# A change to a kernel

A Trainium2 kernel in Tile for eight cores. Each change is traced through the code before it is run; then its result is given, and at the end why.

## The inputs

From the reference program:

~~~python
D_MODEL = 1024
BATCH = 1
SEQ = 256
DEPTH = 2
GRID_W = 64
CTX_LEN = 256
D_A = 1024
CONV_W = 3
B_HEADS = 16
B_HEAD = 64
D_B = B_HEADS * B_HEAD
R_W = 64
R_A = 64
R_G = 128
GN_EPS = 64e-5
C_HEADS = 16
C_KV = 4
C_GROUP = C_HEADS // C_KV
HEAD_DIM = 64
WINDOW = 128
ATT_BLOCK = 128
ATT_SCALE = HEAD_DIM ** -0.5
ROPE_THETA = 10000.0
NEG_INF = -1e30
D_FF = 2816
NORM_EPS = 1e-6
N_BRANCH = 3
IN_SPLITS = (D_A, D_A, D_A, 3 * D_B, 2 * R_W, 2 * R_A, R_G,
             C_HEADS * HEAD_DIM, C_KV * HEAD_DIM, C_KV * HEAD_DIM, N_BRANCH * D_MODEL)
N_IN = sum(IN_SPLITS)
kernel_name = "hybrid_conv_rwkv7_swa_diffusion_trunk"
_drawn_inputs = setup_float32
def setup_float32(seed: int = 0) -> dict:
    key = jax.random.key(0)
    ks = iter(jax.random.split(key, 40))
    f = jnp.float32
    L = DEPTH
    def nrm(shape, scale):
        return jax.random.normal(next(ks), shape, f) * scale
    def gain(shape):
        return 1.0 + nrm(shape, 0.05)
    return {
        'x': nrm((BATCH, SEQ, D_MODEL), 1.0),
        'c': nrm((BATCH, D_MODEL), 1.0),
        'ctx': nrm((BATCH, CTX_LEN, D_MODEL), 1.0),
        'c_ctx': nrm((D_MODEL,), 1.0),
        'ada_w': nrm((L, D_MODEL, 6 * D_MODEL), 0.5 * D_MODEL ** -0.5),
        'ada_b': nrm((L, 6 * D_MODEL), 0.02),
        'norm1_g': gain((L, D_MODEL)),
        'w_in': nrm((L, D_MODEL, N_IN), D_MODEL ** -0.5),
        'conv_a_w': nrm((L, CONV_W, D_A), CONV_W ** -0.5),
        'a_out_w': nrm((L, D_A, D_MODEL), D_A ** -0.5),
        'rwkv_mu': jax.random.uniform(next(ks), (L, 2, 3 * D_B), f, 0.0, 0.4),
        'rwkv_w0': jax.random.uniform(next(ks), (L, 2, D_B), f, -6.0, -1.0),
        'rwkv_w2': nrm((L, 2, R_W, D_B), 0.5 * R_W ** -0.5),
        'rwkv_a0': nrm((L, 2, D_B), 0.1),
        'rwkv_a2': nrm((L, 2, R_A, D_B), R_A ** -0.5),
        'rwkv_g2': nrm((L, R_G, D_B), R_G ** -0.5),
        'rwkv_k_k': 0.85 + nrm((L, D_B), 0.05),
        'rwkv_k_a': gain((L, D_B)),
        'rwkv_r_k': nrm((L, B_HEADS, B_HEAD), 0.1),
        'rwkv_ln_g': gain((L, D_B)),
        'rwkv_ln_b': nrm((L, D_B), 0.02),
        'rwkv_out_w': nrm((L, D_B, D_MODEL), D_B ** -0.5),
        'attn_sink': nrm((L, C_HEADS), 0.5),
        'attn_out_w': nrm((L, C_HEADS * HEAD_DIM, D_MODEL), (C_HEADS * HEAD_DIM) ** -0.5),
        'w_o': nrm((L, D_MODEL, D_MODEL), D_MODEL ** -0.5),
        'norm2_g': gain((L, D_MODEL)),
        'ffn_up': nrm((L, D_MODEL, 2 * D_FF), D_MODEL ** -0.5),
        'ffn_conv': nrm((L, CONV_W, 2 * D_FF), CONV_W ** -0.5),
        'ffn_down': nrm((L, D_FF, D_MODEL), D_FF ** -0.5),
        'final_norm_g': gain((D_MODEL,)),
    }
def setup_float32(seed=0):
    import zlib
    import numpy as np
    out = dict(_drawn_inputs(seed))
    spreads = {}
    factors = {'rwkv_w2': 8.0,
     'rwkv_a0': 8.0,
     'rwkv_k_k': 4.118,
     'rwkv_k_a': 4.099,
     'rwkv_ln_g': 8.0,
     'rwkv_ln_b': 8.0,
     'attn_sink': 64.0,
     'norm2_g': 2.758}
    for name, (base, spread) in spreads.items():
        noise = np.random.default_rng([zlib.crc32(name.encode()), seed]).standard_normal(out[name].shape)
        drawn = base * np.exp(spread * noise) if base else spread * noise
        out[name] = __import__('jax').numpy.asarray(drawn.astype(out[name].dtype))
    for name, factor in factors.items():
        out[name] = (out[name] * factor).astype(out[name].dtype)
    return out
def setup_inputs():
    return {k: jnp.asarray(v).astype(jnp.bfloat16) for k, v in setup_float32(0).items()}
~~~

## The kernel

This version passes the check below. Parts that the changes do not touch are left out, as marked.

~~~python
import numpy as np
import ml_dtypes
import concourse.bass as bass
from concourse import mybir
from concourse.kernels.custom_comms.mesh import tile_mesh_allgather_device, tile_mesh_alltoall_device
A = mybir.AluOpType
F = mybir.ActivationFunctionType
BF = mybir.dt.bfloat16
F32 = mybir.dt.float32
C8 = ("core_a", "core_b", "hbm")
RG = [list(range(8))]
KAP = float(np.exp(-0.5) * 0.5)
NT = 256
# ... lines 14 to 25 left out
def _consts():
# ... lines 27 to 93 left out
    rope = np.concatenate([np.cos(ang), np.sin(ang)], 1).astype(np.float32)
    return (early, packed), cols, rope
def kernel(tc, ins, outs):
    nc = tc.nc
    V, S, G, T = nc.vector, nc.scalar, nc.gpsimd, nc.tensor
# ... lines 99 to 112 left out
    live = []
# ... lines 114 to 130 left out
class _Body:
    def __init__(self, tc, nc, ins, out, P, W, PS, packed, ccols, rope_np):
        self.tc, self.nc, self.ins, self.out = tc, nc, ins, out
# ... lines 134 to 140 left out
    def wt(self, shape, tag, dt=BF, bufs=2):
        self.uid += 1
        return self.W.tile(list(shape), dt, name=f"{tag}_{self.uid}", tag=tag, bufs=bufs)
    def ps(self, shape, tag="mm", dt=F32):
        self.uid += 1
        bufs = {"mm": 3, "rk": 5}[tag]
        return self.PS.tile(list(shape), dt, name=f"ps_{tag}_{self.uid}", tag=tag, bufs=bufs)
    def c(self, name):
        o, n = self.ccols[name]
        return self.cst[:, o:o + n]
    def evac(self, o, i, scale=None):
        nc = self.nc
        self.evn ^= 1
        if self.evn:
            if scale is None:
                nc.scalar.activation(o, i, F.Copy)
            else:
                nc.scalar.activation(o, i, F.Copy, scale=scale)
        else:
            if scale is None:
                nc.vector.tensor_copy(o, i)
            else:
                nc.vector.tensor_scalar(out=o, in0=i, scalar1=scale, scalar2=None, op0=A.mult)
    def mmk(self, o, pairs):
        n = len(pairs)
        for i, (l, r) in enumerate(pairs):
            self.nc.tensor.matmul(o, l, r, start=(i == 0), stop=(i == n - 1))
    def setup(self):
        nc, ins = self.nc, self.ins
        sy, sc, G = nc.sync, nc.scalar, nc.gpsimd
        V, S, T = nc.vector, nc.scalar, nc.tensor
        pid = sy.partition_id()
        self.pid = pid
        ce_d = nc.inline_tensor(self.packed[0], name="cearly")
        cst_d = nc.inline_tensor(self.packed[1], name="cpack")
        rope_d = nc.inline_tensor(self.rope_np, name="rope")
        ne = self.packed[0].shape[1]
        self.cst = self.pt([128, ne + self.packed[1].shape[1]], BF, "cst")
        self.rope = self.pt([128, 512], F32, "rope")
        rA = self.pt([44, 128], BF, "rowsA")
        rows = self.pt([96, 128], BF, "rowsB")
        V.memset(rows[:], 0.0)
        def prow(eng, r0, src, t=None):
            t = rows if t is None else t
            eng.dma_start(out=t[r0:r0 + src.shape[0], 0:src.shape[-1]], in_=src)
# ... lines 186 to 225 stand in the diff
        cth = self.pt([128, 16], F32, "cth")
        S.activation(cth[:], cps[:, 0:16], F.Tanh, scale=0.5)
        ch2 = self.pt([128, 16], F32, "ch2")
        V.tensor_scalar(out=ch2[:], in0=cps[:, 0:16], scalar1=0.5, scalar2=None, op0=A.mult)
        self.sc = self.pt([128, 2, 8], BF, "scb")
        V.scalar_tensor_tensor(out=self.sc[:].rearrange("p v k -> p (v k)"), in0=cth[:], scalar=1.0, in1=ch2[:], op0=A.add, op1=A.mult)
        self.PA = self.pt([128, 28], F32, "PA")
        V.tensor_copy(self.PA[:], cps[:, 16:44])
# ... lines 234 to 241 left out
        G.memset(self.ones_f[:], 1.0)
    def params(self):
        nc = self.nc
        V, T = nc.vector, nc.tensor
        pps = self.ps([128, 96], "rk", BF)
        T.transpose(pps[:], self.rows[:], self.c("ident")[0:96, 0:96])
        pt = self.PT
        V.tensor_copy(pt[:], pps[:])
        V.tensor_scalar(out=self.dvA[:], in0=pt[:, 18:26], scalar1=0.5, scalar2=None, op0=A.mult)
        V.tensor_scalar(out=self.dvK[:, 0, :], in0=pt[:, 28:30], scalar1=0.5, scalar2=None, op0=A.mult)
        V.tensor_scalar(out=self.dvK[:, 1, :], in0=pt[:, 28:30], scalar1=-0.5, scalar2=1.0, op0=A.mult, op1=A.add)
        V.tensor_scalar(out=self.dvG[:], in0=pt[:, 30:36], scalar1=0.5, scalar2=None, op0=A.mult)
        m = pt[:, 6:18].rearrange("p (l j e) -> p l j e", l=2, j=2)
        V.tensor_tensor(out=self.dvM[:], in0=m[:, :, 0, :], in1=m[:, :, 1, :], op=A.add)
        V.tensor_scalar(out=self.dvM[:], in0=self.dvM[:], scalar1=-1.0, scalar2=1.0, op0=A.mult, op1=A.add)
    def col(self, name, l, j=0):
        pt = self.PT
        i = {"w0": lambda: self.dvA[:, 2 * l + j:2 * l + j + 1], "a0": lambda: self.dvA[:, 4 + 2 * l + j:5 + 2 * l + j],
             "ka": lambda: self.dvK[:, 0, l:l + 1], "ka1": lambda: self.dvK[:, 1, l:l + 1],
             "rk": lambda: self.dvG[:, l:l + 1], "lng": lambda: self.dvG[:, 2 + l:3 + l], "lnb": lambda: self.dvG[:, 4 + l:5 + l],
             "kk": lambda: pt[:, 26 + l:27 + l],
             "n0": lambda: self.PA[:, 8 * l:8 + 8 * l], "n1": lambda: pt[:, 36 + 8 * l:44 + 8 * l],
             "adab": lambda: self.PA[:, 16 + 6 * l:22 + 6 * l], "fng": lambda: pt[:, 88:96],
             "conv": lambda: pt[:, 3 * l + j:3 * l + j + 1]}[name]
        return i()
    def load_ada(self, l, ms):
        wa = self.ins["ada_w"][l].rearrange("(k p) c -> p k c", p=128)
        for m in ms:
            if m % 2 == 0:
                self._ada_t = self.wt([128, 2, 8, 128], "gx", BF, 6)
            t = self._ada_t[:, m % 2]
            self.nc.sync.dma_start(out=t, in_=wa[:, :, bass.ds(self.pid * 128 + 1024 * m, 128)])
            self.ada[l][m] = t
    def load_w(self, l, part):
        nc, ins = self.nc, self.ins
        sy = nc.sync
        pid = self.pid
        kvh = pid // 2
        w = self.w[l]
        wi = ins["w_in"][l].rearrange("(k p) c -> p k c", p=128)
        def ld(nm, src, n, tag=None):
# ... lines 283 to 323 left out
    def build_diags(self, l, names, eng):
        ident = self.c("ident")
# ... lines 326 to 341 left out
        for nm in names:
# ... lines 343 to 348 left out
    def ada_stage(self, l, ms):
        nc = self.nc
        T, V = nc.tensor, nc.vector
        n = len(ms)
        m0 = ms[0]
        ap = self.ps([128, 2 * n], "rk")
        for i, m in enumerate(ms):
            for k in range(8):
                T.matmul(ap[:, 2 * i:2 * i + 2], self.ada[l][m][:, k, :], self.sc[:, :, k], start=(k == 0), stop=(k == 7))
        mine = self.pt([128, n, 2], F32, f"mmine{l}{m0}_")
        V.tensor_tensor(out=mine[:], in0=ap[:].rearrange("p (m v) -> p m v", v=2),
                        in1=self.col("adab", l)[:, m0:m0 + n].unsqueeze(2).to_broadcast([128, n, 2]), op=A.add)
        mods = self.pt([128, 8, n, 2], F32, f"mods{l}{m0}_")
        tile_mesh_allgather_device(self.tc, mods[:], mine[:], "R p m v -> S p R m v", replica_groups=RG)
        if not hasattr(self, "mod"):
            self.mod = {(a, b): {} for a in range(2) for b in "cl"}
        for v, s in ((0, "l"), (1, "c")):
            d = self.mod[(l, s)]
            for i, m in enumerate(ms):
                j = m // 3
                if l == 1 and s == "c" and j == 1:
                    continue
                if m % 3 == 0:
                    d[f"sh{j}"] = mods[:, :, i, v]
                elif m % 3 == 1:
                    gs = self.pt([128, 8], F32, f"gs{l}{s}{j}_")
                    V.scalar_tensor_tensor(out=gs[:], in0=mods[:, :, i, v], scalar=1.0, in1=self.col(f"n{j}", l), op0=A.add, op1=A.mult)
                    d[f"gs{j}"] = gs
                else:
                    if j == 0:
                        gh = self.pt([128, 8], F32, f"gh{l}{s}_")
                        V.tensor_scalar(out=gh[:], in0=mods[:, :, i, v], scalar1=0.5, scalar2=None, op0=A.mult)
                        d["g0"] = gh[:]
                    else:
                        d["g1"] = mods[:, :, i, v]
    def rsq(self, x, n, mul, eps, dt=BF, pn=128):
        V = self.nc.vector
        v = self.wt([pn, n], f"rqv{n}", F32, 3)
        V.tensor_scalar(out=v[:], in0=x, scalar1=mul, scalar2=eps, op0=A.mult, op1=A.add)
        I32 = mybir.dt.int32
        y = self.wt([pn, n], f"rqy{n}", F32, 6)
        V.tensor_scalar(out=y[:].bitcast(I32), in0=v[:].bitcast(I32), scalar1=-0.5, scalar2=float(0x5f3759df), op0=A.mult, op1=A.add)
# ... lines 391 to 398 left out
    def head_rsq(self, sq, eps, tag="mm"):
        T = self.nc.tensor
        p = self.ps([128, 4], "rk")
        for t in range(2):
            T.matmul(p[:, 2 * t:2 * t + 2], sq[:, t * 128:(t + 1) * 128], self.c("bone2"), start=True, stop=True)
        y = self.rsq(p[:], 4, eps[0], eps[1])
        o = self.ps([128, NT], tag)
        for t in range(2):
            for hh in range(2):
                T.matmul(o[hh * 64:hh * 64 + 64, t * 128:(t + 1) * 128], y[:, 2 * t + hh:2 * t + hh + 1].to_broadcast([128, 64]), self.c("ident"), start=True, stop=True)
        return o
    def norm_first(self, s):
        nc = self.nc
# ... lines 412 to 422 stand in the diff
        tp = []
        for k in range(0, 8, 4):
            p = self.ps([128, 4, 256], "mm" if s == "c" else "rk", BF)
            for kk in range(4):
                for t in range(2):
                    T.transpose(p[:, kk, t * 128:(t + 1) * 128], xn[:, t, (k + kk) * 128:(k + kk + 1) * 128], ident)
            tp.append(p)
        return tp
    def res_first(self, s):
        nc = self.nc
        po = self.ps([128, 8, 32], "rk", BF)
        for k in range(8):
            nc.tensor.transpose(po[:, k, :], self.xo[s][:, k * 128:(k + 1) * 128], self.c("ident")[0:32, 0:32])
        xf = self.wt([128, 8, 32], f"xr{s}", F32, 2)
        nc.vector.tensor_copy(xf[:], po[:])
        self.xres = getattr(self, "xres", {})
        self.xres[s] = xf
    def mod_first(self, s, tp):
        nc = self.nc
        m = self.mod[(0, s)]
        h = self.wt([128, 8, NT], "h", BF, 2)
        self.hl = getattr(self, "hl", {})
        for k in range(8):
            i = tp[k // 4][:, k % 4, :]
            if k % 2 == 0:
                nc.vector.tensor_scalar(out=h[:, k, :], in0=i, scalar1=m["gs0"][:, k:k + 1], scalar2=m["sh0"][:, k:k + 1], op0=A.mult, op1=A.add)
            else:
                nc.scalar.activation(h[:, k, :], i, F.Identity, scale=m["gs0"][:, k:k + 1], bias=m["sh0"][:, k:k + 1])
        return [h[:, k, :] for k in range(8)]
    def sumsq_rstd(self, x2, dt):
        nc = self.nc
        sq = self.wt([128, 8, 32], "s", BF, 11)
        nc.scalar.activation(sq[:], x2[:], F.Square)
        pc = self.ps([32, 1], "mm")
        self.mmk(pc[:], [(sq[:, k, :], self.c("ones")[:, 0:1]) for k in range(8)])
        return self.rsq(pc[:], 1, 1.0 / 1024, 1e-6, dt, 32)
    def norm_mod(self, l, s, j, hs):
        nc = self.nc
        V, S, T, G = nc.vector, nc.scalar, nc.tensor, nc.gpsimd
        m = self.mod[(l, s)]
        x2 = self.xres[s]
        y = self.sumsq_rstd(x2, BF)
        bc = lambda c: c.unsqueeze(2).to_broadcast([128, 8, 32])
        xg = self.wt([128, 8, 32], "sf", F32, 3)
        G.tensor_tensor(out=xg[:], in0=x2[:], in1=bc(m[f"gs{j}"][:]), op=A.mult)
        yield
        p = self.ps([128, 32], "mm")
        T.matmul(p[:], y[:, 0:1].to_broadcast([32, 128]), self.c("ident")[0:32, 0:32], start=True, stop=True)
        hx = self.wt([128, 8, 32], "sf", F32, 3)
        V.tensor_tensor(out=hx[:], in0=xg[:], in1=p[:].unsqueeze(1).to_broadcast([128, 8, 32]), op=A.mult)
        ho = self.wt([128, 8, 32], "s", BF, 11)
        V.tensor_tensor(out=ho[:], in0=hx[:], in1=bc(m[f"sh{j}"]), op=A.add)
        h = self.wt([128, 8, NT], "h", BF, 2)
        tile_mesh_allgather_device(self.tc, h[:], ho[:].rearrange("p k t -> p (k t)"), "R p f -> S p R f", replica_groups=RG, stream=s)
        hv = h[:].rearrange("p r (k t) -> p r k t", k=8)
        hs[s] = [hv[:, :, k, :] for k in range(8)]
        yield
    def proj(self, w, h, c0=0, cn=128):
        p = self.ps([cn, NT], "mm")
        self.mmk(p[:], [(w[:, k, c0:c0 + cn], h[k]) for k in range(8)])
        return p
    def tconv(self, dg, j0, x, w=128, tag="mm"):
        T = self.nc.tensor
# ... lines 486 to 490 left out
    def rwkv_prep(self, l, s, H, full, R):
        nc = self.nc
        V, S, T, G = nc.vector, nc.scalar, nc.tensor, nc.gpsimd
# ... lines 494 to 519 left out
        for d in range(2):
            wp2 = self.ps([128, NT], "mm")
            T.matmul(wp2[:], w["a2"][d * 64:d * 64 + 64, :], al[d * 64:d * 64 + 64, :], start=True, stop=True)
            t2 = self.wt([128, NT], f"tha{d}", BF, 1)
# ... lines 524 to 526 left out
        rs = self.head_rsq(sq, (1.0, 1e-12))
        xr = self.wt([128, NT], "s", BF, 11)
# ... lines 529 to 531 left out
        V.scalar_tensor_tensor(out=kk[:], in0=k[:], scalar=self.col("kk", l), in1=rs[:], op0=A.mult, op1=A.mult)
        yield
        E = []
        for d in range(2):
# ... lines 536 to 547 left out
            pm = self.wt([128, 2], f"pm{d}", F32)
# ... lines 549 to 568 left out
        for d in range(2):
            E1, E2, pe, pm, o = E[d]
            AR = self.wt([128, 2, 2, 128], f"AR{d}")
            BK = self.wt([128, 2, 2, 128], f"BK{d}")
# ... lines 573 to 585 left out
            V.tensor_tensor(out=R[d]["BK"][:, :, 1, :], in0=r3(kd), in1=E[d][1][:], op=A.mult)
# ... lines 587 to 594 left out
        vt = self.wt([128, 2, 128], "vt", BF, 2)
        V.tensor_copy(vt[:], vtp[:])
        R["vt"] = vt
        yield
        if full:
            ks = self.wt([128, NT], "s", BF, 11)
            G.tensor_tensor(out=ks[:], in0=kds[0][:], in1=kds[1][:], op=A.add)
            bs = self.wt([128, NT], "s", BF, 11)
            V.scalar_tensor_tensor(out=bs[:], in0=ks[:], scalar=self.col("rk", l), in1=r[:], op0=A.mult, op1=A.mult)
            bp = self.ps([128, NT], "mm")
            T.matmul(bp[:], self.c("bones"), bs[:], start=True, stop=True)
            bon = self.wt([128, NT], "bon")
            V.tensor_tensor(out=bon[:], in0=bp[:], in1=v[:], op=A.mult)
            R["bon"] = bon
            yield
    def rwkv_g(self, l, s, h, out):
# ... lines 611 to 613 left out
        nc.scalar.activation(gt[:], self.proj(w["lora"], h, 256)[:], F.Tanh, scale=0.5)
# ... lines 615 to 618 left out
        nc.scalar.activation(g[:], gp[:], F.Copy)
        out[s] = g
        yield
    def rwkv_inv(self, sets, out):
        nc = self.nc
        V, S, T, G = nc.vector, nc.scalar, nc.tensor, nc.gpsimd
        ident = self.c("ident")
        Q = {}
        for s, d, R in sets:
            AR, BK = R[d]["AR"], R[d]["BK"]
            X = self.wt([128, 4, 4, 128], f"X{d}", BF, 2)
            for c in range(2):
                for hh in range(2):
                    q = c * 2 + hh
                    hs = slice(hh * 64, hh * 64 + 64)
                    px = self.ps([128, 512], "rk")
                    ar = AR[hs, c].rearrange("p a t -> p (a t)")
                    T.matmul(px[:, 0:256], BK[hs, c, 0, :], ar, start=True, stop=True)
                    T.matmul(px[:, 256:512], BK[hs, c, 1, :], ar, start=True, stop=True)
                    mk = self.c(f"m4_{d}").rearrange("p (a t) -> p a t", a=2)
                    V.tensor_tensor(out=X[:, 0:2, q, :], in0=px[:, 0:256].rearrange("p (a t) -> p a t", a=2), in1=mk, op=A.mult)
                    S.activation(X[:, 2:4, q, :], px[:, 256:512].rearrange("p (a t) -> p a t", a=2), F.Copy)
                    G.tensor_tensor(out=X[:, 2:4, q, :], in0=X[:, 2:4, q, :], in1=mk, op=A.mult)
                yield
            Tm = self.wt([128, 4, 128], f"T{d}", BF, 2)
            TT = self.wt([128, 4, 128], f"TT{d}", BF, 2)
            idb = ident.unsqueeze(1).to_broadcast([128, 4, 128])
            V.tensor_tensor(out=X[:, 0], in0=X[:, 0], in1=idb, op=A.add)
            V.tensor_tensor(out=TT[:], in0=X[:, 0], in1=self.c(f"m1_{d}").unsqueeze(1).to_broadcast([128, 4, 128]), op=A.mult)
            ptt = self.ps([128, 4, 128], "rk", BF)
            for q in range(4):
                T.transpose(ptt[:, q, :], TT[:, q, :], ident)
# ... lines 651 to 656 stand in the diff
            last = b == LEVELS[-1]
            n = 64 // b
            for s, d, R in sets:
                D = Q[(s, d)]
                X, Tm, TT = D["X"], D["Tm"], D["TT"]
                Wz = self.wt([128, 4, 128], "wz", BF, 6)
                G.tensor_copy(Wz[:], idb)
                pw = self.ps([128, 4, n, b], "rk")
                tsel = sel(Tm[:], b, d == 1)
                for q in range(4):
                    T.matmul(pw[:, q], X[:, 0, q, :], tsel[:, q], start=True, stop=True)
                wsel = sel(Wz[:], b, d == 1)
                mw = self.c(f"mw_{d}_{b}").rearrange("p (n b) -> p n b", b=b)
                V.tensor_tensor(out=wsel, in0=pw[:], in1=mw.unsqueeze(1).to_broadcast([128, 4, n, b]), op=A.mult)
                D["wz"], D["wsel"], D["tsel"] = Wz, wsel, tsel
                yield
            for s, d, R in sets:
                D = Q[(s, d)]
                Tm, TT, Wz, wsel, tsel = D["Tm"], D["TT"], D["wz"], D["wsel"], D["tsel"]
                if not last:
                    pt = self.ps([128, 4, n, b], "rk")
                    for q in range(4):
                        T.matmul(pt[:, q], TT[:, q, :], wsel[:, q], start=True, stop=True)
                ptt = self.ps([128, 4, n, b], "rk")
                ttsel = sel(TT[:], b, d == 0)
                for q in range(4):
                    T.matmul(ptt[:, q], Wz[:, q, :], ttsel[:, q], start=True, stop=True)
# ... lines 684 to 780 stand in the diff
        nc = self.nc
        V, S, T = nc.vector, nc.scalar, nc.tensor
        w = self.w[l]
        o = 0 if s == "c" else NT
        if s == "c":
            self.kT = self.wt([128, 512], "kT", BF, 1)
            self.vA = self.wt([128, 4, 64], "vA", BF, 2)
        kT, vA = self.kT, self.vA
        p = self.proj(w["kv"], h)
        x = self.wt([128, NT], "s", BF, 11)
        S.activation(x[:], p[:], F.Copy)
# ... lines 792 to 796 left out
        else:
            t = self.wt([128, NT], "s", BF, 11)
            V.tensor_tensor(out=t[:], in0=pd[:], in1=self.rope[:, 0:NT], op=A.mult)
            pr = self.ps([128, NT], "mm")
            T.matmul(pr[:], self.c("dperm"), x[:], start=True, stop=True)
            t2 = self.wt([128, NT], "s", BF, 11)
            V.tensor_tensor(out=t2[:], in0=pr[:], in1=self.rope[:, NT:2 * NT], op=A.mult)
            V.tensor_tensor(out=kT[:, NT:2 * NT], in0=t[:], in1=t2[:], op=A.add)
        yield
        pv = self.ps([128, 2, 128], "mm", BF)
        for t in range(2):
            T.transpose(pv[:, t, :], x[:, t * 128:(t + 1) * 128], self.c("ident"))
        V.tensor_copy(vA[:, o // 128:o // 128 + 2, :], pv[:, :, 64:128])
        yield
    def rope_apply(self, p, dst, scale):
        nc = self.nc
        V, S, T = nc.vector, nc.scalar, nc.tensor
        x = self.wt([128, NT], "s", BF, 11)
        S.activation(x[:], p[:], F.Copy, scale=scale)
        pr = self.ps([128, NT], "mm")
        T.matmul(pr[:], self.c("perm"), x[:], start=True, stop=True)
        t = self.wt([128, NT], "s", BF, 11)
        V.tensor_tensor(out=t[:], in0=x[:], in1=self.rope[:, 0:NT], op=A.mult)
        t2 = self.wt([128, NT], "s", BF, 11)
        V.tensor_tensor(out=t2[:], in0=pr[:], in1=self.rope[:, NT:2 * NT], op=A.mult)
        V.tensor_tensor(out=dst, in0=t[:], in1=t2[:], op=A.add)
    def attn(self, l, s, h, ec):
        nc = self.nc
        V, S, T = nc.vector, nc.scalar, nc.tensor
        w = self.w[l]
        ident = self.c("ident")
# ... lines 828 to 830 left out
        if s == "c":
            S.activation(q[:], p[:], F.Copy, scale=0.125)
# ... lines 833 to 838 left out
        def unit(t, hh):
            hs = slice(hh * 64, hh * 64 + 64)
            p = self.ps([128, 512], "mm")
            pn = p[:, 0:nk * 128]
            if s == "c":
                T.matmul(pn, q[hs, t * 128:(t + 1) * 128], kT[hs, 0:256], start=True, stop=True)
            else:
                T.matmul(pn, q[hs, t * 128:(t + 1) * 128], kT[hs, :], start=True, stop=False)
                mk = 3 if t == 0 else 2
                T.matmul(p[:, mk * 128:(mk + 1) * 128], ident, self.c(f"am{t}"), start=False, stop=True)
            st = self.wt([128, 6], "st", F32, 8)
            sk = w["sink"][:, hh:hh + 1]
# ... lines 851 to 857 stand in the diff
            V.tensor_tensor(out=st[:, 4:5], in0=st[:, 2:3], in1=st[:, 3:4], op=A.add)
            V.reciprocal(st[:, 5:6], st[:, 4:5])
            yield
            pT = self.ps([128, 4, 128], "mm", BF)
            for k in range(nk):
                T.transpose(pT[:, k, :], e[:, k, :], ident)
            eT = self.wt([128, 4, 128], "eT", BF, 2)
            S.activation(eT[:, 0:nk, :], pT[:, 0:nk, :], F.Copy)
            yield
            po = self.ps([128, 64], "mm")
            self.mmk(po[:], [(eT[:, k, :], vA[:, k, :]) for k in range(nk)])
            V.tensor_scalar(out=obs[t][:, hh, :], in0=po[:], scalar1=st[:, 5:6], scalar2=None, op0=A.mult)
            yield
            if hh == 1:
                pt = self.ps([128, 128], "mm", BF)
                T.transpose(pt[:], obs[t][:].rearrange("p a b -> p (a b)"), ident)
                V.tensor_copy(yt[:, t * 128:(t + 1) * 128], pt[:])
                yield
        us = [unit(t, hh) for t in range(2) for hh in range(2)]
        yield from _weave((us[0], 1, 0), (us[1], 1, 2), (us[2], 1, 4), (us[3], 1, 6))
        ec[s] = self.gather(yt[:], "ec", s)
        yield
    def conv_branch(self, l, s, h, ea):
        nc = self.nc
        V, S, T = nc.vector, nc.scalar, nc.tensor
        w = self.w[l]
        ac = self.wt([128, NT], "s", BF, 11)
        S.activation(ac[:], self.proj(w["cc"], h)[:], F.Copy)
        yield
        z = self.wt([128, NT], "s", BF, 11)
        V.tensor_tensor(out=z[:], in0=self.proj(w["cx"], h)[:], in1=ac[:], op=A.mult)
        yield
        ab = self.wt([128, NT], "s", BF, 11)
        S.activation(ab[:], self.proj(w["cb"], h)[:], F.Copy)
# ... lines 892 to 894 left out
        V.tensor_tensor(out=y[:], in0=p[:], in1=ab[:], op=A.mult)
        ea[s] = self.gather(y[:], "ea", s)
        yield
    def gates(self, l, s, h, out):
        r = out[s] = []
        for nm in ("ga", "gb", "gc"):
            t = self.wt([128, NT], f"{nm}t{s}", BF, 1)
            self.nc.scalar.activation(t[:], self.proj(self.w[l][nm], h)[:], F.Tanh, scale=0.5)
            r.append(t)
            yield
    def gather(self, mine, tag, s, bufs=2):
        e = self.wt([128, 8, NT], "gx", BF, 6)
        tile_mesh_allgather_device(self.tc, e[:], mine, "R p f -> S p R f", replica_groups=RG, stream=s)
        return e
    def merge(self, l, s, gts, eas, ebs, ecs):
        nc = self.nc
        V, S, T = nc.vector, nc.scalar, nc.tensor
# ... lines 912 to 914 left out
        for nm, e, g in (("oa", ea, gt[0]), ("oc", ec, gt[2]), ("ob", eb, gt[1])):
# ... lines 916 to 922 left out
        V.tensor_tensor(out=m1[:], in0=ts[0][:], in1=ts[1][:], op=A.add)
        m2 = self.wt([128, NT], "s", BF, 11)
        V.tensor_tensor(out=m2[:], in0=m1[:], in1=ts[2][:], op=A.add)
# ... lines 926 to 929 left out
        for m in range(8):
            self.mmk(p[:, m, :], [(w["wo"][:, k, m * 128:(m + 1) * 128], em[:, k, :]) for k in range(8)])
        self.resid(s, p, self.mod[(l, s)]["g0"])
        yield
    def resid(self, s, p, g):
        V = self.nc.vector
        t = self.wt([128, 8, 32], "sf", F32, 3)
        V.tensor_tensor(out=t[:], in0=p[:], in1=g.unsqueeze(2).to_broadcast([128, 8, 32]), op=A.mult)
        x2 = self.wt([128, 8, 32], f"xr{s}", F32, 2)
        V.tensor_tensor(out=x2[:], in0=t[:], in1=self.xres[s][:], op=A.add)
        self.xres[s] = x2
    def ffn(self, l, s, hs):
        nc = self.nc
        V, S, T = nc.vector, nc.scalar, nc.tensor
# ... lines 944 to 946 left out
        h = hs[s]
        for i, n in enumerate((128, 128, 96)):
            us = []
            for half, nm in enumerate(("fg", "fv")):
                u = self.wt([n, NT], "s", BF, 11)
                self.evac(u[:], self.proj(w[nm], h, i * 128, n)[:])
                us.append(u)
                yield
            pg = self.tconv(dg, i * 3, us[0], n)
            th = self.wt([n, NT], "s", BF, 11)
            S.activation(th[:], pg[:], F.Tanh, scale=0.5)
            sg = self.wt([n, NT], "s", BF, 11)
            V.scalar_tensor_tensor(out=sg[:], in0=th[:], scalar=1.0, in1=pg[:], op0=A.add, op1=A.mult)
# ... lines 960 to 962 left out
            acts.append((a, n))
            yield
        pd = self.wt([128, 8, 8, 32], "gx", BF, 6)
        for m in range(0, 8, 2):
            p = self.ps([128, 2, NT], "mm")
            for j in range(2):
                self.mmk(p[:, j, :], [(w["fd"][0:n, i, (m + j) * 128:(m + j + 1) * 128], a[:]) for i, (a, n) in enumerate(acts)])
            self.evac(pd[:, :, m:m + 2, :], p[:].rearrange("p m (r t) -> p r m t", r=8), 0.5)
            yield
        rd = self.wt([128, 8, NT], "gx", BF, 6)
# ... lines 973 to 975 left out
        self.mmk(p[:].rearrange("p k t -> p (k t)"), [(self.c("ident"), rd[:, k, :]) for k in range(8)])
        self.resid(s, p, self.mod[(l, s)]["g1"])
        yield
    def final(self):
        nc = self.nc
        V, S, T = nc.vector, nc.scalar, nc.tensor
        ident = self.c("ident")
        x2 = self.xres["l"]
        y = self.sumsq_rstd(x2, F32)
        xs = self.wt([128, 8, 32], "s", BF, 11)
        V.tensor_tensor(out=xs[:], in0=x2[:], in1=self.col("fng", 0).unsqueeze(2).to_broadcast([128, 8, 32]), op=A.mult)
# ... lines 987 to 993 stand in the diff
        e = self.wt([32, 8, 1024], "wwo", BF, 1)
        tile_mesh_allgather_device(self.tc, e[:], o[:], "R p f -> S p R f", replica_groups=RG, stream="l")
        nc.sync.dma_start(out=self.out[0].rearrange("(r p) f -> p r f", p=32), in_=e[:])
    def chain(self, st, R, DD, Sst, last):
        for i in range(2):
            for d in range(2):
                cs = (0, 1) if d == 0 else (1, 0)
                if st == "c" and i == 0:
                    Sst[(st, d, cs[0])] = None
                if i == 0:
                    nx = (st, cs[1])
                elif st == "c":
# ... lines 1006 to 1012 stand in the diff
    def stream(self, l, s, h, E, full):
        R, DD, Sst = E["R"], E["DD"], E["Sst"]
        yield from self.rwkv_prep(l, s, h, full, R[s])
        E["prep_" + s] = True
        inv = self.rwkv_inv([(s, d, R[s]) for d in range(2)], DD)
        if full:
            fill = _seq(self.conv_branch(l, s, h[s], E["ea"]), self.att_kv(l, s, h[s]),
                        _weave(self.attn(l, s, h[s], E["ec"]), self.gates(l, s, h[s], E["gt"])), self.rwkv_g(l, s, h[s], E["g"]))
# ... lines 1021 to 1026 stand in the diff
        if not full:
            return
        Ds = [DD[(s, d)] for d in range(2)]
        Ss = [{c: Sst[(s, d, c)] for c in range(2)} for d in range(2)]
        yield from self.rwkv_out(l, s, R[s], Ds, Ss, E["g"], E["eb"])
        yield from self.merge(l, s, E["gt"], E["ea"], E["eb"], E["ec"])
        yield from self.norm_mod(l, s, 1, E["h2"])
        yield from self.ffn(l, s, E["h2"])
    def run(self):
# ... lines 1036 to 1044 stand in the diff
            h[s] = self.mod_first(s, tps[s])
            self.res_first(s)
        self.build_diags(0, ("ffn",), nc.gpsimd)
        E0, E1 = self.layer_env(), self.layer_env()
        h1 = {}
        def prog(s):
            yield from self.stream(0, s, h, E0, True)
            if s == "c":
                self.ada_stage(1, range(6))
                self.build_diags(1, ("mu", "conv"), nc.gpsimd)
            else:
                self.load_w(1, 1)
                self.load_w(1, 2)
            yield from self.norm_mod(1, s, 0, h1)
            if s == "l":
                self.load_w(1, 3)
                self.build_diags(1, ("ffn",), nc.gpsimd)
            yield from self.stream(1, s, h1, E1, s == "l")
        def extra():
            for _ in range(60):
                yield
            self.ada_stage(0, (2, 3, 4, 5))
            for _ in range(20):
                yield
            self.load_w(1, 0)
            self.load_ada(1, range(6))
        _drain(_weave(prog("c"), (prog("l"), 1, 20), extra()))
        self.final()
~~~

## The check

Each version is built for the chip and then run in the instruction-level simulator with its race detector on. The run must end, and the outputs must be finite and agree with the reference within bounds. A version can fail by a data race, a semaphore race, a deadlock, NaN or inf, wrong values, a read of memory that it has not written, or a refusal by the build. The simulator fills memory that was never written with NaN and refuses most reads of bytes that still belong to an earlier tile. Tile gives a tile its slot at its first write; tiles of one tag take their slots in the order in which the code first writes them, while other ready work may be reordered; a deadlock over slots is found when the kernel is built.

## Change 1, to the kernel above

~~~diff
--- before.py
+++ after.py
@@ -186,40 +186,46 @@
         xt, xo = {}, {}
         for s in "cl":
             xt[s] = self.wt([128, 2, 1024], "gx", BF, 6)
-            xo[s] = self.wt([32, 1024], "xown", BF, 2)
+            xo[s] = self.wt([32, 1024], "xown", BF, 1)
         self.xt, self.xo = xt, xo
         self.ada = {0: {}, 1: {}}
+        self.w = {0: {}, 1: {}}
+        adat = self.wt([128, 2, 8, 128], "gx", BF, 6)
+        self.xn = {s: self.wt([128, 2, 1024], "gx", BF, 6) for s in "cl"}
+        sc.dma_start(out=self.cst[:, 0:ne], in_=ce_d[:])
         sc.dma_start(out=xt["c"][:], in_=ins["ctx"][0].rearrange("(t p) c -> p t c", p=128))
         prow(sc, 0, ins["c"][0].rearrange("(r q) -> r q", q=128), rA)
         prow(sc, 8, ins["c_ctx"][:].rearrange("(r q) -> r q", q=128), rA)
-        sc.dma_start(out=self.cst[:, 0:ne], in_=ce_d[:])
-        prow(sc, 16, ins["norm1_g"].rearrange("l (r q) -> (l r) q", q=128), rA)
-        sc.dma_start(out=xt["l"][:], in_=ins["x"][0].rearrange("(t p) c -> p t c", p=128))
-        prow(sy, 32, ins["ada_b"].rearrange("l (m q) -> (l m) q", q=1024)[:, bass.ds(pid * 128, 128)], rA)
-        self.load_ada(0, (0, 1))
         prow(G, 18, ins["rwkv_w0"].rearrange("l d q -> (l d) q"))
         prow(G, 22, ins["rwkv_a0"].rearrange("l d q -> (l d) q"))
         prow(G, 26, ins["rwkv_k_k"][:, :])
         prow(G, 28, ins["rwkv_k_a"][:, :])
         prow(G, 30, ins["rwkv_r_k"].rearrange("l h k -> l (h k)"))
-        prow(sy, 6, ins["rwkv_mu"].rearrange("l j (e q) -> (l j e) q", q=1024)[:, bass.ds(pid * 128, 128)])
-        prow(sy, 32, ins["rwkv_ln_g"][:, :])
-        prow(sy, 34, ins["rwkv_ln_b"][:, :])
-        prow(sy, 0, ins["conv_a_w"].rearrange("l t q -> (l t) q"))
-        prow(sy, 36, ins["norm2_g"].rearrange("l (r q) -> (l r) q", q=128))
-        prow(sy, 88, ins["final_norm_g"][:].rearrange("(r q) -> r q", q=128))
-        for i, w in enumerate((128, 128, 96)):
-            prow(sy, 52 + 12 * i, ins["ffn_conv"].rearrange("l t (h q) -> (l t h) q", q=2816)[:, bass.ds(pid * 352 + i * 128, w)])
-        self.w = {0: {}, 1: {}}
-        self.load_w(0, 0)
-        sy.dma_start(out=self.cst[:, ne:], in_=cst_d[:])
-        sy.dma_start(out=self.rope[:], in_=rope_d[:])
-        for s, nm in (("c", "ctx"), ("l", "x")):
-            sy.dma_start(out=xo[s][:], in_=ins[nm][0][bass.ds(pid * 32, 32), :])
-        self.load_w(0, 1)
-        self.load_ada(0, (2, 3, 4, 5))
-        self.load_w(0, 2)
-        self.load_w(0, 3)
+        prow(G, 32, ins["rwkv_ln_g"][:, :])
+        prow(G, 34, ins["rwkv_ln_b"][:, :])
+        prow(G, 0, ins["conv_a_w"].rearrange("l t q -> (l t) q"))
+        prow(G, 36, ins["norm2_g"].rearrange("l (r q) -> (l r) q", q=128))
+        prow(G, 88, ins["final_norm_g"][:].rearrange("(r q) -> r q", q=128))
+        with self.tc.manual_schedule(engines={mybir.EngineType.SP}):
+            wa = ins["ada_w"][0].rearrange("(k p) c -> p k c", p=128)
+            for m in range(2):
+                sy.dma_start(out=adat[:, m], in_=wa[:, :, bass.ds(pid * 128 + 1024 * m, 128)])
+                self.ada[0][m] = adat[:, m]
+            prow(sy, 32, ins["ada_b"].rearrange("l (m q) -> (l m) q", q=1024)[:, bass.ds(pid * 128, 128)], rA)
+            prow(sy, 16, ins["norm1_g"].rearrange("l (r q) -> (l r) q", q=128), rA)
+            sy.dma_start(out=xt["l"][:], in_=ins["x"][0].rearrange("(t p) c -> p t c", p=128))
+            prow(sy, 6, ins["rwkv_mu"].rearrange("l j (e q) -> (l j e) q", q=1024)[:, bass.ds(pid * 128, 128)])
+            for i, w in enumerate((128, 128, 96)):
+                prow(sy, 52 + 12 * i, ins["ffn_conv"].rearrange("l t (h q) -> (l t h) q", q=2816)[:, bass.ds(pid * 352 + i * 128, w)])
+            self.load_w(0, 0)
+            sy.dma_start(out=self.cst[:, ne:], in_=cst_d[:])
+            sy.dma_start(out=self.rope[:], in_=rope_d[:])
+            self.load_w(0, 1)
+            for s, nm in (("c", "ctx"), ("l", "x")):
+                sy.dma_start(out=xo[s][:], in_=ins[nm][0][bass.ds(pid * 32, 32), :])
+            self.load_ada(0, (2, 3, 4, 5))
+            self.load_w(0, 2)
+            self.load_w(0, 3)
         ident = self.c("ident")
         cps = self.ps([128, 44], "rk", BF)
         T.transpose(cps[:], rA[:], ident[0:44, 0:44])
@@ -412,11 +418,10 @@
         V, S, T = nc.vector, nc.scalar, nc.tensor
         ident = self.c("ident")
         xt = self.xt[s]
-        xn = self.wt([128, 2, 1024], "gx", BF, 6)
+        xn = self.xn[s]
         ss = self.wt([128, 2], "ss", F32, 2)
         for t in range(2):
-            junk = self.wt([128, 1024], "junk", BF, 1)
-            S.activation(junk[:], xt[:, t, :], F.Square, accum_out=ss[:, t:t + 1])
+            S.activation(xn[:, t, :], xt[:, t, :], F.Square, accum_out=ss[:, t:t + 1])
         rr = self.rsq(ss[:], 2, 1.0 / 1024, 1e-6, F32)
         for t in range(2):
             V.tensor_scalar(out=xn[:, t, :], in0=xt[:, t, :], scalar1=rr[:, t:t + 1], scalar2=None, op0=A.mult)
@@ -651,6 +656,24 @@
             S.activation(Tm[:], ptt[:], F.Copy)
             Q[(s, d)] = dict(X=X, Tm=Tm, TT=TT, R=R)
             yield
+        def pre(s, d, R):
+            AR, BK, vt = R[d]["AR"], R[d]["BK"], R["vt"]
+            X = Q[(s, d)]["X"]
+            pr = self.ps([128, 2, 2, 128], "rk")
+            for c in range(2):
+                for hh in range(2):
+                    hs = slice(hh * 64, hh * 64 + 64)
+                    T.matmul(pr[:, c, 0, hs], X[:, 2, c * 2 + hh, :], vt[:, c, hs], start=True, stop=True)
+                T.matmul(pr[:, c, 1, :], AR[:, c, 0, :], ident, start=True, stop=True)
+            rhs = self.wt([128, 2, 2, 128], f"rhs{d}", BF, 1)
+            S.activation(rhs[:], pr[:], F.Copy)
+            pb = self.ps([128, 2, 2, 128], "rk", BF)
+            for c in range(2):
+                for j in range(2):
+                    T.transpose(pb[:, c, j, :], BK[:, c, j, :], ident)
+            BKt = self.wt([128, 2, 2, 128], f"BKt{d}", BF, 2)
+            V.tensor_copy(BKt[:], pb[:])
+            Q[(s, d)]["rhs"], Q[(s, d)]["BKt"] = rhs, BKt
         def sel(t, b, odd):
             return t.rearrange("p q (n e b) -> p q n e b", e=2, b=b)[:, :, :, 1 if odd else 0, :]
         for b in LEVELS:
@@ -684,97 +707,110 @@
                 if not last:
                     S.activation(tsel, pt[:], F.Copy)
                 S.activation(ttsel, ptt[:], F.Copy)
+                if b == 8:
+                    pre(s, d, R)
                 yield
         for s, d, R in sets:
             D0 = Q[(s, d)]
-            X, TT = D0["X"], D0["TT"]
-            AR, BK, vt = R[d]["AR"], R[d]["BK"], R["vt"]
-            D = dict(X=X)
+            X, TT, rhs, BKt = D0["X"], D0["TT"], D0["rhs"], D0["BKt"]
+            AR = R[d]["AR"]
+            pu = self.ps([128, 4, 128], "rk")
+            for q in range(4):
+                c, hh = q // 2, q % 2
+                T.matmul(pu[:, q, :], TT[:, q, :], rhs[:, c, :, hh * 64:hh * 64 + 64], start=True, stop=True)
+            U = self.wt([128, 4, 128], f"U{d}", BF, 2)
+            S.activation(U[:, 0:2], pu[:, 0:2], F.Copy)
+            V.tensor_copy(U[:, 2:4], pu[:, 2:4])
+            yield
+            pg = self.ps([128, 2, 64], "rk")
+            pq = self.ps([128, 2, 128], "rk")
+            for q in range(4):
+                c, hh = q // 2, q % 2
+                hs = slice(hh * 64, hh * 64 + 64)
+                T.matmul(pg[hs, c, :], U[:, q, 64:128], BKt[:, c, 0, hs], start=True, stop=True)
+                T.matmul(pq[hs, c, :], U[:, q, 64:128], X[:, 1, q, :], start=True, stop=True)
+            GT = self.wt([128, 2, 64], f"GT{d}", BF, 2)
+            V.tensor_tensor(out=GT[:], in0=pg[:], in1=self.c("identS").unsqueeze(1).to_broadcast([128, 2, 64]), op=A.add)
+            Qt = self.wt([128, 2, 128], f"Q{d}", BF, 2)
+            V.tensor_tensor(out=Qt[:], in0=pq[:], in1=AR[:, :, 1, :], op=A.add)
+            out[(s, d)] = dict(X=X, U=U, BKt=BKt, GT=GT, Q=Qt)
+            yield
+    def rwkv_indep(self, l, s, R, DD, full):
+        nc = self.nc
+        V, S, T = nc.vector, nc.scalar, nc.tensor
+        vt = R["vt"]
+        for d in range(2):
+            D = DD[(s, d)]
+            p = self.ps([128, 2, 64], "rk")
             for c in range(2):
-                pr = self.ps([128, 2, 128], "rk")
                 for hh in range(2):
                     hs = slice(hh * 64, hh * 64 + 64)
-                    T.matmul(pr[:, 0, hs], X[:, 2, c * 2 + hh, :], vt[:, c, hs], start=True, stop=True)
-                T.matmul(pr[:, 1, :], AR[:, c, 0, :], ident, start=True, stop=True)
-                rhs = self.wt([128, 2, 128], f"rhs{d}{c}", BF, 1)
-                S.activation(rhs[:], pr[:], F.Copy)
-                pu = self.ps([128, 2, 128], "rk")
+                    self.mmk(p[hs, c, :], [(D["BKt"][:, c, 0, hs], D["U"][:, c * 2 + hh, 0:64]), (D["BKt"][:, c, 1, hs], vt[:, c, hs])])
+            bv = self.wt([128, 2, 64], f"Bv{d}", F32, 2)
+            V.tensor_copy(bv[:], p[:])
+            D["Bv"] = bv
+            yield
+        if full:
+            py = self.ps([128, 2, 128], "rk")
+            for c in range(2):
                 for hh in range(2):
-                    T.matmul(pu[:, hh, :], TT[:, c * 2 + hh, :], rhs[:, :, hh * 64:hh * 64 + 64], start=True, stop=True)
-                U = self.wt([128, 2, 128], f"U{d}{c}", BF, 2)
-                V.tensor_copy(U[:], pu[:])
-                pb = self.ps([128, 2, 128], "rk")
-                for j in range(2):
-                    T.matmul(pb[:, j, :], BK[:, c, j, :], ident, start=True, stop=True)
-                BKt = self.wt([128, 2, 128], f"BKt{d}{c}", BF, 2)
-                S.activation(BKt[:], pb[:], F.Copy)
-                pg = self.ps([128, 64], "rk")
-                for hh in range(2):
+                    q = c * 2 + hh
                     hs = slice(hh * 64, hh * 64 + 64)
-                    T.matmul(pg[hs, :], U[:, hh, 64:128], BKt[:, 0, hs], start=True, stop=True)
-                GT = self.wt([128, 64], f"GT{d}{c}", BF, 2)
-                V.tensor_tensor(out=GT[:], in0=pg[:], in1=self.c("identS"), op=A.add)
-                pq = self.ps([128, 128], "rk")
-                for hh in range(2):
-                    hs = slice(hh * 64, hh * 64 + 64)
-                    T.matmul(pq[hs, :], U[:, hh, 64:128], X[:, 1, c * 2 + hh, :], start=True, stop=True)
-                Qt = self.wt([128, 128], f"Q{d}{c}", BF, 2)
-                V.tensor_tensor(out=Qt[:], in0=pq[:], in1=AR[:, c, 1, :], op=A.add)
-                D[c] = dict(U=U, BKt=BKt, GT=GT, Q=Qt)
-                yield
-            out[(s, d)] = D
-    def chain_step(self, R, D, d, c, Ss, nxt_pm, want_next):
-        nc = self.nc
-        V, S, T = nc.vector, nc.scalar, nc.tensor
-        if not want_next:
-            return None
-        Dc, vt = D[c], R["vt"]
+                    prs = []
+                    for d in range(2):
+                        D = DD[(s, d)]
+                        prs.append((vt[:, c, hs], D["X"][:, 3, q, :]))
+                        prs.append((D["U"][:, q, 0:64], D["X"][:, 1, q, :]))
+                    self.mmk(py[hs, c, :], prs)
+            yi = self.wt([128, 2, 128], "yi", F32, 1)
+            S.activation(yi[:], py[:], F.Copy)
+            R["yi"] = yi
+            yield
+    def chain_step(self, R, D, d, c, Ss, nxt_pm):
+        nc = self.nc
+        V, T, G = nc.vector, nc.tensor, nc.gpsimd
+        sc = self.wt([128, 1], f"scl{d}", F32, 3)
+        G.tensor_tensor(out=sc[:], in0=R[d]["pe"][:, c:c + 1], in1=nxt_pm, op=A.mult)
+        n = self.wt([128, 64], f"St{d}", BF, 4)
+        if Ss is None:
+            G.tensor_scalar(out=n[:], in0=D["Bv"][:, c, :], scalar1=sc[:, 0:1], scalar2=None, op0=A.mult)
+            return n
+        bs = self.wt([128, 64], f"Bs{d}", F32, 2)
+        G.tensor_scalar(out=bs[:], in0=D["Bv"][:, c, :], scalar1=sc[:, 0:1], scalar2=None, op0=A.mult)
         p = self.ps([128, 64], "rk")
         for hh in range(2):
             hs = slice(hh * 64, hh * 64 + 64)
-            T.matmul(p[hs, :], Dc["BKt"][:, 0, hs], Dc["U"][:, hh, 0:64], start=True, stop=False)
-            T.matmul(p[hs, :], Dc["BKt"][:, 1, hs], vt[:, c, hs], start=False, stop=(Ss is None))
-            if Ss is not None:
-                T.matmul(p[hs, :], Dc["GT"][hs, :], Ss[hs, :], start=False, stop=True)
-        sc = self.wt([128, 1], f"scl{d}", F32, 3)
-        V.tensor_tensor(out=sc[:], in0=R[d]["pe"][:, c:c + 1], in1=nxt_pm, op=A.mult)
-        n = self.wt([128, 64], f"St{d}", BF, 3)
-        V.tensor_scalar(out=n[:], in0=p[:], scalar1=sc[:, 0:1], scalar2=None, op0=A.mult)
+            T.matmul(p[hs, :], D["GT"][hs, c, :], Ss[hs, :], start=True, stop=True)
+        V.scalar_tensor_tensor(out=n[:], in0=p[:], scalar=sc[:, 0:1], in1=bs[:], op0=A.mult, op1=A.add)
         return n
     def rwkv_out(self, l, s, R, Ds, Sst, gg, eb):
         nc = self.nc
         V, S, T = nc.vector, nc.scalar, nc.tensor
-        yb = self.wt([128, NT], "s", BF, 11)
+        g1 = self.wt([128, NT], "s", BF, 11)
+        S.activation(g1[:], gg[s][:], F.Copy, scale=self.col("lng", l))
+        b1 = self.wt([128, NT], "s", BF, 11)
+        V.scalar_tensor_tensor(out=b1[:], in0=R["bon"][:], scalar=self.col("lnb", l), in1=gg[s][:], op0=A.add, op1=A.mult)
+        py = self.ps([128, 2, 128], "rk")
         for c in range(2):
-            py = self.ps([128, 128], "rk")
             for hh in range(2):
                 hs = slice(hh * 64, hh * 64 + 64)
-                prs = []
-                for d in range(2):
-                    Dc = Ds[d][c]
-                    X = Ds[d]["X"]
-                    prs.append((R["vt"][:, c, hs], X[:, 3, c * 2 + hh, :]))
-                    prs.append((Dc["U"][:, hh, 0:64], X[:, 1, c * 2 + hh, :]))
-                    if Sst[d][c] is not None:
-                        prs.append((Sst[d][c][hs, :], Dc["Q"][hs, :]))
-                self.mmk(py[hs, :], prs)
-            S.activation(yb[:, c * 128:(c + 1) * 128], py[:], F.Copy)
-            yield
+                self.mmk(py[hs, c, :], [(Sst[d][c][hs, :], Ds[d]["Q"][hs, c, :]) for d in range(2) if Sst[d][c] is not None])
+        yb = self.wt([128, 2, 128], "s", BF, 11)
+        V.tensor_tensor(out=yb[:], in0=py[:], in1=R["yi"][:], op=A.add)
+        yield
         pc = self.ps([128, NT], "mm")
-        T.matmul(pc[:], self.c("center"), yb[:], start=True, stop=True)
+        T.matmul(pc[:], self.c("center"), yb[:].rearrange("p c t -> p (c t)"), start=True, stop=True)
         ysq = self.wt([128, NT], "s", BF, 11)
         S.activation(ysq[:], pc[:], F.Square)
         yc = self.wt([128, NT], "s", BF, 11)
-        S.activation(yc[:], pc[:], F.Copy)
+        V.tensor_tensor(out=yc[:], in0=pc[:], in1=g1[:], op=A.mult)
         yield
         rs = self.head_rsq(ysq, (1.0 / 64, 64e-5))
         yield
         t1 = self.wt([128, NT], "s", BF, 11)
-        V.scalar_tensor_tensor(out=t1[:], in0=yc[:], scalar=self.col("lng", l), in1=rs[:], op0=A.mult, op1=A.mult)
-        t2 = self.wt([128, NT], "s", BF, 11)
-        V.scalar_tensor_tensor(out=t2[:], in0=R["bon"][:], scalar=self.col("lnb", l), in1=t1[:], op0=A.add, op1=A.add)
+        V.tensor_tensor(out=t1[:], in0=rs[:], in1=yc[:], op=A.mult)
         yr = self.wt([128, NT], "yr")
-        V.tensor_tensor(out=yr[:], in0=t2[:], in1=gg[s][:], op=A.mult)
+        V.tensor_tensor(out=yr[:], in0=t1[:], in1=b1[:], op=A.add)
         eb[s] = self.gather(yr[:], "eb", s)
         yield
     def att_kv(self, l, s, h):
@@ -851,7 +887,7 @@
             V.reduce_max(st[:, 0:1], pn, axis=mybir.AxisListType.X)
             V.tensor_scalar(out=st[:, 1:2], in0=st[:, 0:1], scalar1=sk, scalar2=-1.0, op0=A.max, op1=A.mult)
             yield
-            e = self.wt([128, 4, 128], "pe_", BF, 3)
+            e = self.wt([128, 4, 128], "pe_", BF, 2)
             ef = e[:, 0:nk, :].rearrange("p a b -> p (a b)")
             S.activation(ef, pn, F.Exp, bias=st[:, 1:2], accum_out=st[:, 2:3])
             S.activation(st[:, 3:4], sk, F.Exp, bias=st[:, 1:2])
@@ -987,7 +1023,7 @@
         p = self.ps([32, 8, 128], "mm", BF)
         for k in range(8):
             T.transpose(p[:, k, :], xs[:, k, :], ident)
-        o = self.wt([32, 1024], "xown", BF, 2)
+        o = self.wt([32, 1024], "xown", BF, 1)
         pf = p[:].rearrange("p k d -> p (k d)")
         S.activation(o[:, 0:512], pf[:, 0:512], F.Copy, scale=y[:, 0:1])
         V.tensor_scalar(out=o[:, 512:1024], in0=pf[:, 512:1024], scalar1=y[:, 0:1], scalar2=None, op0=A.mult)
@@ -1006,7 +1042,7 @@
                     nx = ("l", cs[0])
                 else:
                     continue
-                Sst[(nx[0], d, nx[1])] = self.chain_step(R[st], DD[(st, d)], d, cs[i], Sst[(st, d, cs[i])], R[nx[0]][d]["pm"][:, nx[1]:nx[1] + 1], True)
+                Sst[(nx[0], d, nx[1])] = self.chain_step(R[st], DD[(st, d)], d, cs[i], Sst[(st, d, cs[i])], R[nx[0]][d]["pm"][:, nx[1]:nx[1] + 1])
             yield
     def layer_env(self):
         return dict(R={"c": {}, "l": {}}, DD={}, g={}, ea={}, eb={}, ec={}, gt={}, xg={}, h2={}, xn={}, Sst={})
@@ -1021,6 +1057,7 @@
         else:
             fill = self.att_kv(l, s, h[s])
         yield from _weave(inv, fill)
+        yield from self.rwkv_indep(l, s, R[s], DD, full)
         while not ("prep_l" in E and "prep_c" in E):
             yield
         yield from self.chain(s, R, DD, Sst, s == "l")
@@ -1036,9 +1073,9 @@
         nc = self.nc
         self.setup()
         tps, h = {}, {}
+        self.ada_stage(0, (0, 1))
         for s in ("c", "l"):
             tps[s] = self.norm_first(s)
-        self.ada_stage(0, (0, 1))
         self.params()
         self.build_diags(0, ("mu", "conv"), nc.vector)
         for s in ("c", "l"):
~~~

### Trace

1. The hunks in order.
 - setup: `"xown"` goes from 2 bufs to 1. `adat` and `self.xn` are created in setup under tag `"gx"` (6 bufs). Row loads move between queues. All SP loads stand under `manual_schedule(engines={mybir.EngineType.SP})`, with `load_w(0, 1)` now before the `xo` loads.
 - norm_first: `xn = self.xn[s]`; Square writes into `xn`, and `junk` is gone.
 - rwkv_inv: new `pre` at b == 8 with `rhs{d}` (1 buf) and `BKt{d}` (2); final loop batched over both chunks.
 - New `rwkv_indep` (`Bv{d}`, `yi` with 1 buf). `chain_step` is partly on GpSimd, with `Bs{d}` at 2 and `St{d}` at 4. `rwkv_out` is rearranged.
 - attn: `pe_` 3 to 2. final: `xown` 1 buf. chain: one argument fewer. stream: the `rwkv_indep` call. run: `ada_stage(0, (0, 1))` before both `norm_first`.

2. Row coverage. rA receives rows 0-7, 8-15, 16-31 and 32-43, which is 44 of 44. `rows` receives 18-21, 22-25, 26-27, 28-29, 30-31, 32-33, 34-35, 0-5, 36-51 and 88-95, then 6-17 and 52-63, 64-75, 76-87 on SP. All 96 are covered, and `V.memset(rows[:], 0.0)` fills the tail of the 96-wide pieces. The transposes in setup and params read no unwritten row. Closed.

3. Names. `self.w` exists before `load_w(0, 0)`. `self.ada[0][m] = adat[:, m]` is [128, 8, 128], which is what `self.ada[l][m][:, k, :]` indexes. `ada_stage(0, (0, 1))` reads `self.sc`, `PA` and `adat`, all written in setup. In `norm_first`, Square fills xn[:, t, :] and the later `tensor_scalar` overwrites the same bytes, a tracked write after write. Closed.

4. `xown` with one slot. The writes in setup, in code order, are `xo["c"]` and then `xo["l"]`, both in `sy.dma_start(out=xo[s][:], ...)`. `xo["c"]` is last read by `res_first("c")`: `nc.tensor.transpose(po[:, k, :], self.xo[s][:, k * 128:(k + 1) * 128], ...)`. The DMA into `xo["l"]` therefore cannot start before those eight transposes. That is only a delay if they can run without anything queued behind that DMA.

5. What stands behind it on SP? The engine is under a manual schedule, so its work keeps the written order: `xo["l"]`, then `self.load_ada(0, (2, 3, 4, 5))`, `self.load_w(0, 2)`, `self.load_w(0, 3)`. `load_ada` creates a `"gx"` tile at m = 2 and another at m = 4. Their first writes are these blocked DMAs.

6. The `gx` order by first write. In the code it is: xt["c"] (1), adat (2), xt["l"] (3), ada 2/3 (4), ada 4/5 (5), xn["c"] (6), xn["l"] (7). Creating `self.xn` early does not move 6 and 7 forward, since a slot is given at first write. Their first writes are the Square activations in `norm_first`. Tiles of one tag are first written in code order, so xn["c"] waits for tiles 4 and 5 to have been started, even with slots free. xn["l"], the seventh tile, also needs a slot given back, which adat yields after `ada_stage(0, (0, 1))` or xt["c"] after `norm_first("c")`.

7. Does `res_first("c")` need xn? Not by data; its operands are `xo["c"]` and ident. Its output is `po = self.ps([128, 8, 32], "rk", BF)`. The printed first writes of tag `rk` before it are: cps, `ap` of `ada_stage(0, (0, 1))`, two tiles of `norm_first("l")` (`"mm" if s == "c" else "rk"`), and pps of params. Code order puts po behind the two `norm_first("l")` tiles, whose first write is `T.transpose(p[:, kk, ...], xn[:, t, ...], ident)` with xn["l"].

8. Closing the chain: xo["l"] DMA waits for the release of xo["c"]; that waits for the transposes into po; po waits in `rk` order for the first write of `norm_first("l")`'s tiles; those read xn["l"]; xn["l"] follows xn["c"], which follows ada 2/3 and ada 4/5 in `gx` order; and these stand behind the xo["l"] DMA on SP. The chain ends where it began.

9. Is some link absent before the change? With two `xown` slots the xo["l"] DMA had no wait on `res_first("c")`, so the ada loads went ahead and the same `gx` and `rk` orders were harmless. SP was also not held to the written order there. Could another queue write ada 2/3? No, `load_ada` uses `self.nc.sync.dma_start` and is called inside the `with`. The cycle stands.

10. `pre`: `pr` [128, 2, 2, 128] F32 is 2048 bytes, one bank, which the Trainium skill's PSUM page gives as the limit for one matmul output. The transposes to `pb` are BF with unit step and even runs. `hs` slices keep each group's output in its own partitions and columns, and the groups run one after another, so a later `start` clears no open sum. Legal.

11. `rhs{d}` with one slot is shared by streams c and l. If `pre("l")` comes before c's final loop, rhs of l waits for c's `pu` matmuls while its `pr` holds an `rk` slot. With d = 0 and 1 that is two of five held, and three remain for c's levels. No cycle is visible here.

12. `yi` with one slot: the l version waits for c's read in `rwkv_out`, holding one `rk` bank at most. c's chain needs only `prep_l`, already traced by then. No cycle.

13. `chain_step`: the GpSimd operands `Bv`, `pe`, `pm`, `sc`, `Bs` and `n` are all SBUF, as the GPSIMD page demands. `p` in PSUM is read by VectorE only. `GT[hs, c, :]` and `Ss[hs, :]` share partitions. `Bv` is written by `rwkv_indep` before the chain of the same stream. Algebra: (GT·S + B)·sc = p·sc + B·sc. Matches.

14. `rwkv_out`: the old form was (bon + lnb + yc·lng·rs)·g. The new one is (bon + lnb)·g + rs·(yc·lng·g). Equal up to rounding. `yi` holds the terms without state, and py adds the Q terms. For c the d = 0 chunk 0 and d = 1 chunk 1 states are None, yet each c keeps one pair, so `mmk` never gets an empty list.

15. Weighing. The arithmetic, row coverage and engine rules close. The fault of steps 4-8 comes first and does not depend on timing: it follows from slot order and the fixed SP order. Since slot cycles are found at build, the forecast is a deadlock reported there. The remaining doubt is how strictly the two tag orders in steps 6 and 7 bind.

Verdict before the run: it deadlocks (chance of passing: 21 in 100).

### Result

The version deadlocked.

~~~text
concourse.bass_interp.DeadlockException: Deadlock detected!
Tile C0_218_911 (needed by I-912, InstMemset from kernel.py::543) is waiting for a slot of tag 'C0' of pool 'work' (bufs=1); all of that tag's slots are held by C0_103_491.
Tile C1_230_946 (needed by I-947, InstMemset from kernel.py::543) is waiting for a slot of tag 'C1' of pool 'work' (bufs=1); all of that tag's slots are held by C1_109_508.
Tile wz_292_1173 (needed by I-1174, InstTensorCopy from kernel.py::686) is waiting for a slot of tag 'wz' of pool 'work' (bufs=6); all of that tag's slots are held by wz_182_771, wz_187_787, wz_224_928, wz_236_963, wz_257_1047, wz_267_1075.
Tile xown_8_113 (needed by I-172, InstDMACopy from kernel.py::225) is waiting for a slot of tag 'xown' of pool 'work' (bufs=1); all of that tag's slots are held by xown_6_111.
Tile wlora_591_2476 (needed by I-2477, InstDMACopy from kernel.py::290) is waiting for a slot of tag 'wlora' of pool 'work' (bufs=1); all of that tag's slots are held by wlora_12_142.
Tile ww2_593_2482 (needed by I-2483, InstDMACopy from kernel.py::299) is waiting for a slot of tag 'ww2' of pool 'work' (bufs=1); all of that tag's slots are held by ww2_14_148.
Tile wa2_594_2484 (needed by I-2485, InstDMACopy from kernel.py::299) is waiting for a slot of tag 'wa2' of pool 'work' (bufs=1); all of that tag's slots are held by wa2_15_150.
Tile wg2_765_3211 (needed by I-3212, InstDMACopy from kernel.py::302) is waiting for a slot of tag 'wg2' of pool 'work' (bufs=1); all of that tag's slots are held by wg2_16_154.
If the tiles on a line above must be live at the same time, raise bufs= for their tag or give some of them another tag.
Core 0, ins I-174, InstDMACopy from kernel.py::279 deadlocked waiting for instruction I-172, InstDMACopy from kernel.py::225 to start in instruction I-174
Core 0, ins I-175, InstDMACopy from kernel.py::279 deadlocked waiting for instruction I-174, InstDMACopy from kernel.py::279 to start in instruction I-175
[cut]
~~~

## Trying a fix

Steps 4 to 8 found it: xown_8_113 is xo["l"], kept by I-172 (line 225) from the slot of xown_6_111, xo["c"]; I-174 and I-175 (line 279) are the load_ada DMAs held behind it. Issuing those before the xo loads cuts the cycle and keeps bufs=1.

~~~diff
--- before.py
+++ after.py
@@ -222,7 +222,7 @@
             sy.dma_start(out=self.rope[:], in_=rope_d[:])
             self.load_w(0, 1)
+            self.load_ada(0, (2, 3, 4, 5))
             for s, nm in (("c", "ctx"), ("l", "x")):
                 sy.dma_start(out=xo[s][:], in_=ins[nm][0][bass.ds(pid * 32, 32), :])
-            self.load_ada(0, (2, 3, 4, 5))
             self.load_w(0, 2)
             self.load_w(0, 3)
~~~

Both ada tiles take gx slots four and five without waiting, so xn["c"] and then xn["l"] can be written, the rk order reaches po, and xo["c"] is released. No space is added. load_w(0, 2) and load_w(0, 3) still stand behind the xo["l"] DMA, harmless unless a left-out line puts them ahead of po in a tag. A later slot cycle over gx or rk, hidden so far, is the main doubt. Chance of passing: 77 in 100.

The patched version passed the check.

The run confirms that the loop over slots is gone and that no other fault stops the version in the simulator; the patched version was not run on a chip. The patch cures the fault for the check and keeps `xown` at one slot. It gives up the earlier place of the `xo` loads, and the loads of `self.load_w(0, 2)` and `self.load_w(0, 3)` still wait behind the release of `xo["c"]`. That nothing up to `po` needs these rested on left-out lines.

## Why change 1 failed

The deciding rule is stated with the check: a tile gets its slot at its first write, and tiles of one tag are first written in code order. To it comes the written order that `manual_schedule` holds on SP, which the printed waits between the SP loads bear out. Before the change the second `xown` slot protected these lines, because the load of `xo["l"]` then waited for no release.

On a chip. The build stops while the instructions are being ordered, so no program exists and nothing reaches a chip.

The trace in hindsight. The forecast of a deadlock was right. Step 4 found the single slot, step 5 the held SP order, and steps 6 to 8 closed the loop. The first result prints the `xown` wait and the SP waits, but not the `gx` and `rk` links doubted in step 15. The patched version moves only the ada loads ahead of the `xo` loads and passes, which bears out that those loads stood in the loop; it does not test each tag order alone. Steps 6 and 7 rested on printed first writes, with the bodies of left-out lines unseen. The other tags in the message (`C0`, `C1`, `wz`, `wlora`, `ww2`, `wa2`, `wg2`) were work stuck behind the same loop, since the patch alters none of them. The trace named no second fault, and the run showed none.

To carry over. When a change takes slots from a tag and the queue that writes it keeps a fixed order, follow the first write that now waits for a slot: list what stands behind it on that queue, and check whether the last reader of the tile that holds the slot needs any of that, through data, through slots or through the first-write order of other tags.
